# A change to a kernel

A Trainium2 kernel in raw Bass for eight cores. Each change is traced through the code before it is run; then its result is given, and at the end why.

## The inputs

From the reference program:

~~~python
D_MODEL = 2048
BATCH = 4
SEQ = 2048
DEPTH = 1
DEC_BATCH = 128
DEC_SEQ = 8
PAST_LEN = 16384
POOL_WINDOWS = (2, 4, 8, 16)
POOL_MAX = 16
D_POOL = D_MODEL // 2
POOL_GROUP = D_POOL // 4
POOL_OUT_GROUP = D_MODEL // 4
N_HEADS = 8
DK = 128
DV = 256
D_QK = N_HEADS * DK
D_V = N_HEADS * DV
RET_CHUNK = 128
ROPE_BASE = 10000.0
D_FF = 5632
CONV_K = 3
EPS = 1e-6
IN_SPLITS = (D_POOL, D_QK, D_QK, D_V, D_V, D_MODEL, D_MODEL)
N_IN = sum(IN_SPLITS)
def setup_inputs(seed: int = 0) -> dict:
    key = jax.random.key(seed)
    ks = jax.random.split(key, 20)
    f32 = jnp.float32
    nrm = lambda k, s: jax.random.normal(k, s, f32)
    return {
        "x_prompt": nrm(ks[0], (BATCH, SEQ, D_MODEL)),
        "x_sample": nrm(ks[1], (DEC_BATCH, DEC_SEQ, D_MODEL)),
        "state_pool": nrm(ks[2], (DEC_BATCH, POOL_MAX - 1, D_POOL)),
        "state_ret": 0.1 * nrm(ks[3], (DEC_BATCH, N_HEADS, DK, DV)),
        "state_conv": nrm(ks[4], (DEC_BATCH, CONV_K - 1, 2 * D_FF)),
        "g_pre_mix": 1.0 + 0.02 * nrm(ks[5], (D_MODEL,)),
        "w_in": nrm(ks[6], (D_MODEL, N_IN)) * D_MODEL ** -0.5,
        "w_pool": nrm(ks[7], (4, POOL_GROUP, POOL_OUT_GROUP)) * POOL_GROUP ** -0.5,
        "pool_scale": 1.0 + 0.1 * nrm(ks[8], (D_MODEL,)),
        "gn_gain": 1.0 + 0.02 * nrm(ks[9], (D_V,)),
        "w_out": nrm(ks[10], (D_MODEL, D_MODEL)) * D_MODEL ** -0.5,
        "g_post_mix": 1.0 + 0.02 * nrm(ks[11], (D_MODEL,)),
        "g_pre_ffn": 1.0 + 0.02 * nrm(ks[12], (D_MODEL,)),
        "w_up": nrm(ks[13], (D_MODEL, 2 * D_FF)) * D_MODEL ** -0.5,
        "conv_w": nrm(ks[14], (CONV_K, 2 * D_FF)) * CONV_K ** -0.5,
        "conv_b": 0.01 * nrm(ks[15], (2 * D_FF,)),
        "w_down": nrm(ks[16], (D_FF, D_MODEL)) * D_FF ** -0.5,
        "g_post_ffn": 1.0 + 0.02 * nrm(ks[17], (D_MODEL,)),
    }
~~~

## The kernel

This version passes the check below. Parts that the changes do not touch are left out, as marked.

~~~python
from contextlib import ExitStack
import numpy as np
import concourse.bass as bass
import concourse.mybir as mybir
from concourse.bass_utils import run_bass_kernel_spmd
F32 = mybir.dt.float32
BF16 = mybir.dt.bfloat16
AF = mybir.ActivationFunctionType
ALU = mybir.AluOpType
D = 2048
NIN = 11264
DFF = 5632
H = 8
DK = 128
DV = 256
EPS = 1e-6
NJ = 44
NCORES = 8
GAMMA = [1.0 - 2.0 ** (-5.0 - h) for h in range(H)]
GC_P = [g ** 128 for g in GAMMA]
GC_S = [g ** 8 for g in GAMMA]
CTX, SMP = 0, 9
LOOP = [9, 0, 1, 2, 3, 4, 5, 6, 7, 8]
NF = 1154
SUB = [(0, 386), (386, 770), (770, 1154)]
ROW = 1186
NCV = 1184
class Sem:
    def __init__(self, handle):
        self.h = handle
        self.value = {}
        self.count = 0
    def up(self, key=None, n=1):
        self.count += n
        if key is not None:
            self.value[key] = self.count
        return n
    def at(self, key, numbering):
        return self.value.get(key, 0) if numbering else self.value[key]
class Nothing:
    def __getattr__(self, name):
        return lambda *a, **k: self
class Program:
    def __init__(self, engine, numbering):
        self.engine = engine
        self.numbering = numbering
        self.met = {}
    def wait_ge(self, sem, key):
        self.reach(sem, sem.at(key, self.numbering))
    def wait_own(self, sem):
        self.reach(sem, sem.count)
    def reach(self, sem, v):
        if v > self.met.get(sem, 0):
            self.met[sem] = v
            self.engine.wait_ge(sem.h, v)
def bc(ap, pos, n):
    dims = [list(d) for d in ap.ap]
    dims.insert(1 + pos, [0, n])
    return bass.AP(ap.tensor, ap.offset, dims)
def cols_of(ti):
    return (0, 2) if ti == CTX else (2 + 128 * (ti - 1), 2 + 128 * ti)
def hp_steps():
    steps = []
    cast, seq = [0], [0]
    def sample(k):
        for _ in range(k):
            if cast[0] < 16:
                steps.append(("cast", cast[0]))
                cast[0] += 1
            if seq[0] < 16 and cast[0] > min(seq[0] + 2, 15):
                steps.append(("seq", seq[0]))
                seq[0] += 1
                if seq[0] == 16:
                    steps.append(("so", 0))
    for n in range(10):
        steps.append(("qk", n))
        if n >= 1:
            steps.append(("tr", n - 1))
        if n >= 2:
            sample(1)
# ... lines 81 to 112 left out
HP_STEPS = hp_steps()
TA_AFTER = {1: 0, 2: 1, 4: 2, 5: 3, 7: 4, 8: 5, 10: 6, 11: 7, 13: 8, 14: 9}
UNITS = [(0, 0), (0, 1), (1, 0), (1, 1), (2, 0), "h2", (2, 1), (0, 2), (1, 2), (2, 2)]
UNITS += [(u, c) for u in range(3, 2 * NJ) for c in range(3)]
UP_BANKS = [0, 1, 2, 3, 6, 7, 4, 5]
DOWN_GROUPS = [[[0, 1, 2, 3, 4], [5, 6, 7, 8]], [[0, 1, 2], [3, 4, 5], [6, 7, 8]], [[0, 1, 2], [3, 4, 5], [6, 7, 8]],
               [[0, 1, 2], [3], [4], [5], [6], [7], [8]]]
def ot_bank(n):
    return 4 if n == 0 else 3 if n >= 8 else 2
def down_slot(i):
    return (i + 10) % 16
def build_program():
    nc = bass.Bass("TRN2", target_bir_lowering=False)
    def din(name, shape):
        return nc.dram_tensor(name, list(shape), F32, kind="ExternalInput").ap()
    def dout(name, shape):
        return nc.dram_tensor(name, list(shape), F32, kind="ExternalOutput").ap()
# ... lines 130 to 133 left out
    sr = din("sr", [16, H, DK, DV])
# ... lines 135 to 151 left out
    x1d = nc.dram_tensor("x1d", [9, 128, D], F32).ap()
    fgd = nc.dram_tensor("fgd", [9, 128, 1536], F32).ap()
# ... lines 154 to 159 left out
    nr_s = dout("nr_s", [16, H, DK, DV])
    es = ExitStack()
    with es:
        A = {}
        def place(base, limit, *parts):
            o = base
            for name, nbytes in parts:
                A[name] = o
                o += (nbytes + 31) // 32 * 32
            assert o <= limit, (parts[0][0], o, limit)
            return o
        B_HT, B_MT, B_MISC, B_W, B_F, TOTAL = 0, 40960, 77888, 143936, 209472, 212800
# ... lines 172 to 177 left out
        place(A["G"], B_F, ("x0", 8192), ("x1", 8192), ("x2", 8192))
        place(B_MISC, B_W, ("t1", 2048), ("t2", 2048), ("cs", 5120), ("htok", 28672), ("kp", 14336), ("cs0", 3584),
              ("xa0", 4096), ("xa1", 4096))
        place(A["htok"], B_W, ("mask0", 2048), ("mask1", 2048), ("u", 5120), ("zT", 4640), ("Rf", 2048), ("Rbf", 1024),
              ("qk0", 1024), ("qk1", 1024), ("qkT0", 1024), ("qkT1", 1024), ("v0", 1024), ("v1", 1024), ("vS", 1024),
              ("STm0", 512), ("STm1", 512), ("kpp0", 512), ("kpp1", 512), ("kS", 512), ("on0", 1024), ("on1", 1024),
              ("uo", 1024), ("bands", 2560), ("wpool", 2048), ("qTm", 8192), ("st", 8192), ("Rb", 4096),
              ("kppm", 1024), ("spare", 544))
        place(A["st"], B_W, ("sret", 4 * NF), ("sr", 4 * NF), ("sa", 4 * NF))
        place(B_MISC, B_W, ("bx0", 8192), ("bx1", 8192), ("yg", 8192), ("bb0", 4096), ("bb1", 4096), ("GB", 8192))
        place(B_W - 16384, B_W, ("UT", 16384))
        place(B_MT, B_W, ("actT", NJ * 2304))
        place(B_W, B_F, ("UP", 24576), ("ur0", 4 * ROW), ("ur1", 4 * ROW), ("ur2", 4 * ROW), ("cv0", 4 * NCV),
# ... lines 191 to 196 left out
        arena = es.enter_context(nc.sbuf_tensor("arena", [128, TOTAL // 4], F32))
        ps = es.enter_context(nc.psum_tensor("ps", [128, 4096], F32))
        def V(name, nbytes, dt=F32, pat=None, boff=0, **kw):
            o = A[name] + boff
            ap = arena[:, o // 4:(o + nbytes) // 4]
            if dt == BF16:
                ap = ap.bitcast(BF16)
            if pat:
                ap = ap.rearrange(pat, **kw)
            return ap
        def PSf(b0, nb=1):
            return ps[:, b0 * 512:(b0 + nb) * 512]
        def PSb(b0, nb=1):
            return ps[:, b0 * 512:(b0 + nb) * 512].bitcast(BF16)
        def PH(half):
            return ps[:, half * 256:(half + 1) * 256]
        def S(name):
            return Sem(es.enter_context(nc.semaphore(name)))
        p_tr, p_k, p_M, p_qk, p_v, p_u, p_R, p_att, p_g, p_out, p_h2, p_up, p_dn = map(S, (
            "p_tr", "p_k", "p_M", "p_qk", "p_v", "p_u", "p_R", "p_att", "p_g", "p_out", "p_h2", "p_up", "p_dn"))
        v_nrm, v_hT, v_rot0, v_M, v_rot, v_st, v_gn, v_uo, v_m, v_b, v_h2, v_cv, v_dn = map(S, (
            "v_nrm", "v_hT", "v_rot0", "v_M", "v_rot", "v_st", "v_gn", "v_uo", "v_m", "v_b", "v_h2", "v_cv", "v_dn"))
        a_nrm, a_M, a_v, a_u, a_kpp, a_T, a_st, a_gn, a_z, a_cast, a_sg, a_b, a_cv, a_gl, a_dn = map(S, (
            "a_nrm", "a_M", "a_v", "a_u", "a_kpp", "a_T", "a_st", "a_gn", "a_z", "a_cast", "a_sg", "a_b", "a_cv",
            "a_gl", "a_dn"))
# ... lines 222 to 224 left out
        d_x = [S("d_x%d" % i) for i in range(3)]
        d_wk = [[S("d_wk%d_%d" % (b, h)) for h in range(2)] for b in range(2)]
        d_qk = [S("d_qk%d" % i) for i in range(2)]
        d_v = [S("d_v%d" % i) for i in range(2)]
        d_g = [S("d_g%d" % i) for i in range(6)]
        d_mask = [S("d_mask%d" % i) for i in range(2)]
        d_st = [S("d_st%d" % i) for i in range(4)]
        d_sto = [S("d_sto%d" % i) for i in range(4)]
        d_wo = [S("d_wo%d" % i) for i in range(16)]
        d_bx = [S("d_bx%d" % i) for i in range(2)]
        d_x1 = [S("d_x1%d" % i) for i in range(2)]
        d_ut = [S("d_ut%d" % i) for i in range(2)]
        d_up = [S("d_up%d" % i) for i in range(3)]
        d_dn = [S("d_dn%d" % i) for i in range(16)]
# ... lines 239 to 257 left out
        rowmask = tab[:, 64:80]
# ... lines 259 to 265 left out
        WK = [V(("QK", "Vw")[b], 16384, BF16, "p (k n) -> p k n", k=16) for b in range(2)]
        QK = V("QK", 16384, BF16, "p (k n) -> p k n", k=16)
        Vw = V("Vw", 16384, BF16, "p (k n) -> p k n", k=16)
        Uw = V("Uw", 8192, BF16, "p (k n) -> p k n", k=16)
        G = [V("G", 4096, BF16, "p (k n) -> p k n", boff=4096 * i, k=16) for i in range(6)]
        WO = V("WO", 65536, BF16, "p (k n) -> p k n", k=16)
# ... lines 272 to 285 left out
        qkT = [V("qkT%d" % i, 1024, BF16, "p (h n) -> p h n", h=4) for i in range(2)]
# ... lines 287 to 290 left out
        kS = V("kS", 512, BF16, "p (h n) -> p h n", h=2)
        on = [V("on%d" % i, 1024, BF16) for i in range(2)]
        onS = V("kppm", 1024, BF16)
        uo = V("uo", 1024)
        bands = V("bands", 1024, BF16, "p (b n) -> p b n", b=4)
        bandh = V("bands", 512, BF16, "p (a n) -> p a n", boff=1024, a=2)
        spb = V("bands", 1024, BF16, "p (a n) -> p a n", boff=1536, a=2)
        wpool = V("wpool", 2048, BF16, "p (k n) -> p k n", k=2)
        qTm = V("qTm", 8192, BF16, "p (h n) -> p h n", h=2)
        Rs = [V("st", 2048, F32, "p (h v) -> p h v", boff=2048 * i, h=2) for i in range(4)]
        Rb = [V("Rb", 1024, BF16, "p (h v) -> p h v", boff=1024 * i, h=2) for i in range(4)]
        kppm = [V("kppm", 512, BF16, "p (h n) -> p h n", boff=512 * i, h=2) for i in range(2)]
        sret, sgr, sga = (V(nm, 4 * NF) for nm in ("sret", "sr", "sa"))
        bx = [V("bx%d" % i, 8192) for i in range(2)]
        yg = V("yg", 8192)
        bb = [V("bb%d" % i, 4096, BF16) for i in range(2)]
        GB = V("GB", 8192)
        UT = [V("UT", 8192, BF16, "p (k n) -> p k n", boff=8192 * i, k=16) for i in range(2)]
        UP = [V("UP", 8192, BF16, "p (k n) -> p k n", boff=8192 * i, k=16) for i in range(3)]
# ... lines 310 to 313 left out
        DS = [V("hT", 4096, BF16, "p (k n) -> p k n", boff=4096 * i, k=4) for i in range(10)]
        DS += [V("UP", 4096, BF16, "p (k n) -> p k n", boff=4096 * i, k=4) for i in range(6)]
        GD = V("GD", 8192)
# ... lines 317 to 319 left out
        dx = [V("dx%d" % i, 8192) for i in range(2)]
        def flat(ap):
            return ap.rearrange("p k n -> p (k n)")
        def xsrc(ti):
            if ti == SMP:
                return xs
            return xall[(7 + ti) * 128:(8 + ti) * 128, :]
        def is_smp(n):
            return 1 if n == 0 else 0
        def gate_no(fc, wh, c):
            return 12 * fc + 3 * wh + c
        def tensor_program(e, w):
            freed = {}
            def claim(*halves):
                for hf in halves:
                    for dep in freed.get(hf, ()):
                        w.wait_ge(*dep)
            def release(halves, *deps):
                for hf in halves:
                    freed[hf] = deps
            def transpose_x(idx):
                pb = 4 + 2 * (idx % 2)
                src = htok[idx] if idx < 7 else xa[idx % 2]
                w.wait_ge(a_nrm, ("h", idx))
                claim(*range(2 * pb, 2 * pb + 4))
                pv = PSb(pb, 2)
                for kc in range(16):
                    ins = e.transpose(out=pv[:, kc * 128:(kc + 1) * 128], in_=src[:, kc * 128:(kc + 1) * 128],
                                      identity=identb)
                ins.then_inc(p_tr.h, p_tr.up(idx))
                release(range(2 * pb, 2 * pb + 4), (v_hT, idx))
            def k_proj(blk, t):
                bank = (7 * blk + t) % 4
                w.wait_ge(v_hT, t)
                claim(2 * bank, 2 * bank + 1)
                for kc in range(16):
                    w.wait_ge(d_wk[blk][kc // 8], "all")
                    ins = e.matmul(PSf(bank), lhsT=hT0[:, kc, t * 128:(t + 1) * 128], rhs=WK[blk][:, kc, :],
                                   start=(kc == 0), stop=(kc == 15))
                ins.then_inc(p_k.h, p_k.up((blk, t)))
                release((2 * bank, 2 * bank + 1), (v_rot0, (blk, t)))
# ... lines 361 to 383 left out
            for hp in range(4):
                for step, n in HP_STEPS:
# ... lines 386 to 440 left out
                    elif step == "o":
                        w.wait_ge(v_st, ("S", hp, n))
                        w.wait_ge(a_v, (hp, n))
                        w.wait_ge(a_st, rbf_key)
                        claim(10, 11)
                        for h in range(2):
                            e.matmul(PH(10 + h), lhsT=STm[n % 2][:, h, :], rhs=vb[n % 2][:, h * 256:(h + 1) * 256],
                                     start=True, stop=False)
                            ins = e.matmul(PH(10 + h), lhsT=qkT[n % 2][:, h, :], rhs=Rbf[:, h, :], start=False,
                                           stop=True)
                        ins.then_inc(p_att.h, p_att.up(("o", hp, n)))
                        release((10, 11), (a_gn, (hp, n)))
                        w.wait_ge(a_kpp, (hp, n))
                        claim(12, 13)
                        for h in range(2):
                            ins = e.matmul(PH(12 + h), lhsT=kpp[n % 2][:, h, :], rhs=vb[n % 2][:, h * 256:(h + 1) * 256],
                                           start=True, stop=True)
                        ins.then_inc(p_att.h, p_att.up(("kv", hp, n)))
                        release((12, 13), (v_st, ("R", hp, n)))
                        rbf_key = ("R", hp, n)
                    elif step == "z":
# ... lines 462 to 465 left out
                        for cc in range(2):
# ... lines 467 to 476 left out
                            else:
                                e.matmul(pz[:, cc, :], lhsT=u[ti][:, ch], rhs=bands[:, 0 if ti == 1 else 1, :],
                                         start=True, stop=False)
                                ins = e.matmul(pz[:, cc, :], lhsT=u[ti - 1][:, ch], rhs=bands[:, 2, :], start=False,
                                               stop=True)
                        ins.then_inc(p_att.h, p_att.up(("z", hp, n)))
                        release((6, 7), (a_z, (hp, n)))
                    elif step == "ot":
# ... lines 485 to 489 left out
                        for c in range(4):
                            ins = e.transpose(out=pv[:, c * 128:(c + 1) * 128], in_=src[:, c * 128:(c + 1) * 128],
                                              identity=identb)
                        ins.then_inc(p_att.h, p_att.up(("ot", hp, n)))
                        release((2 * ob, 2 * ob + 1), (a_T, ("ot", hp, n)))
                    elif step == "sv":
                        w.wait_ge(v_st, ("S", hp, 0))
                        w.wait_ge(a_v, (hp, 0))
                        claim(14, 15)
                        for h in range(2):
                            ins = e.matmul(PH(14 + h), lhsT=STm[0][:, h, :], rhs=vS[:, h * 256:(h + 1) * 256],
                                           start=(h == 0), stop=False, skip_group_check=True)
                        ins.then_inc(p_att.h, p_att.up(("sv", hp)))
                    elif step == "seq":
                        s = n
                        w.wait_ge(v_st, ("qTm", hp))
                        w.wait_ge(a_cast, (hp, s))
                        for h in range(2):
                            ins = e.matmul(PH(14 + h), lhsT=qTm[:, h, s * 128:(s + 1) * 128], rhs=Rb[s % 4][:, h, :],
                                           start=False, stop=(s == 15), skip_group_check=True)
                        ins.then_inc(p_att.h, p_att.up(("qR", hp, s)))
                        w.wait_ge(v_st, ("km", hp, s))
                        claim(8, 9)
                        for h in range(2):
                            ins = e.matmul(PH(8 + h), lhsT=kppm[s % 2][:, h, :], rhs=vS[:, h * 256:(h + 1) * 256],
                                           start=True, stop=True)
                        ins.then_inc(p_att.h, p_att.up(("skv", hp, s)))
                        release((8, 9), (v_st, ("Rs", hp, s)))
                    elif step == "so":
# ... lines 519 to 547 left out
            def transpose_h2(t):
                pb = 4 * (t % 2)
                nr = 2 if t == CTX else 128
                w.wait_ge(a_b, ("xb", t))
                claim(*range(2 * pb, 2 * pb + 4))
                pv = PSb(pb, 2)
                for kc in range(16):
                    ins = e.transpose(out=pv[:, kc * 128:kc * 128 + nr], in_=bb[t % 2][0:nr, kc * 128:(kc + 1) * 128],
                                      identity=identb[0:nr, 0:nr])
                ins.then_inc(p_h2.h, p_h2.up(t))
                release(range(2 * pb, 2 * pb + 4), (v_h2, t))
# ... lines 559 to 615 left out
        RD = D ** -0.5
        def scalar_program(e, w):
# ... lines 618 to 642 left out
            def deviation(hp, n):
                b = gns[n % 2]
                w.wait_ge(v_gn, ("var", hp, n))
                e.activation(out=b[:, 16:18], in_=b[:, 16:18], func=AF.Sqrt, scale=1.0, bias=0.0).then_inc(
                    a_gn.h, a_gn.up(("sd", hp, n)))
            def normalise(hp, n, half):
                w.wait_ge(v_gn, ("rs", hp, n))
                dst = onS if n == 0 else on[n % 2]
                b = gns[n % 2]
                for h in range(2):
                    e.activation(out=dst[:, h * 256:(h + 1) * 256], in_=PH(half + h), func=AF.Identity,
                                 scale=b[:, 16 + h:17 + h], bias=b[:, 18 + h:19 + h]).then_inc(
                        a_gn.h, a_gn.up((hp, n)))
            for hp in range(4):
                for step, n in HP_STEPS:
                    ti = LOOP[n] if isinstance(n, int) and n < 10 else None
                    if step == "vb":
                        w.wait_ge(p_v, (hp, n))
                        e.copy(out=vS if n == 0 else vb[n % 2], in_=PSf(1)).then_inc(a_v.h, a_v.up((hp, n)))
                    elif step == "u":
                        w.wait_ge(p_u, (hp, n))
                        e.copy(out=u[ti], in_=PH(4)).then_inc(a_u.h, a_u.up((hp, n)))
                    elif step == "R":
                        w.wait_ge(v_st, ("R0", hp))
                        e.copy(out=Rbf, in_=Rf).then_inc(a_st.h, a_st.up(("R0", hp)))
                    elif step == "tr":
                        w.wait_ge(v_rot, (hp, n))
                        dst = kS if n == 0 else kpp[n % 2]
                        for h in range(2):
                            e.activation(out=dst[:, h, :], in_=qk[n % 2][:, 2 + h, :], func=AF.Copy,
                                         scale=zeta[:, is_smp(n), 2 * hp + h:2 * hp + h + 1]).then_inc(
                                a_kpp.h, a_kpp.up((hp, n)))
                        w.wait_ge(p_att, ("tr", hp, n))
                        e.copy(out=qkT[n % 2], in_=PH(6).bitcast(BF16).rearrange("p (h n) -> p h n", h=4)).then_inc(
                            a_T.h, a_T.up(("tr", hp, n)))
                    elif step == "o":
                        deviation(hp, n)
                        if n < 9:
                            w.wait_ge(v_st, ("R", hp, n))
                            e.copy(out=Rbf, in_=Rf).then_inc(a_st.h, a_st.up(("R", hp, n)))
                        normalise(hp, n, 10)
                    elif step == "so":
                        deviation(hp, 0)
                        normalise(hp, 0, 14)
                    elif step == "z":
                        w.wait_ge(p_att, ("z", hp, n))
                        c0, c1 = cols_of(ti)
                        e.copy(out=zT[:, :, c0:c1], in_=PH(6).rearrange("p (c n) -> p c n", c=2)[:, :, 0:c1 - c0]
                               ).then_inc(a_z.h, a_z.up((hp, n)))
                    elif step == "ot":
                        w.wait_ge(p_att, ("ot", hp, n))
                        c0, c1 = cols_of(ti)
                        pv = PH(2 * ot_bank(n)).bitcast(BF16).rearrange("p (c n) -> p c n", c=4)
                        e.copy(out=mT[:, 4 * hp:4 * hp + 4, c0:c1], in_=pv[:, :, 128 - (c1 - c0):128]).then_inc(
                            a_T.h, a_T.up(("ot", hp, n)))
                    elif step == "cast":
                        w.wait_ge(d_st[n % 4], (hp, n))
                        if n >= 4:
                            w.wait_ge(p_att, ("qR", hp, n - 4))
                        e.copy(out=Rb[n % 4], in_=Rs[n % 4]).then_inc(a_cast.h, a_cast.up((hp, n)))
                    elif step == "g":
                        fc, wh, c = n
                        c0, c1 = SUB[c]
                        bank = (0, 1, 2, 7)[gate_no(fc, wh, c) % 4]
                        if fc == 0 and wh == 0 and c == 0:
                            for b in range(4):
                                w.wait_ge(d_sto[b], (hp, 12 + b))
                            w.wait_ge(v_st, ("Rs", hp, 15))
                            w.wait_own(a_gn)
                            w.wait_own(a_cast)
                        if c == 0 and fc > 0:
                            w.wait_ge(v_m, ("m", hp, fc - 1))
                        w.wait_ge(p_g, (hp, fc, wh, c))
# ... lines 716 to 746 left out
            def gelu(j):
                w.wait_ge(v_cv, ("c", 2 * j + 1))
                e.activation(out=cv[(2 * j + 1) % 3], in_=cv[(2 * j + 1) % 3], func=AF.Gelu_apprx_tanh).then_inc(
                    a_gl.h, a_gl.up(j))
            k = 0
            for item in UNITS:
# ... lines 753 to 769 left out
                if c == 0:
                    e.copy(out=uu[:, 0:386], in_=pb[:, 0:386]).then_inc(a_cv.h, a_cv.up())
                    e.activation(out=cc[:, 0:384], in_=pb[:, 2:386], func=AF.Identity, scale=w2, bias=bb_).then_inc(
                        a_cv.h, a_cv.up((un, c)))
# ... lines 774 to 808 left out
        def vector_program(e, w):
            def root(idx):
                rs = stat[:, 2 * idx + 1:2 * idx + 2]
                w.wait_ge(a_nrm, ("sd", idx))
                e.reciprocal(out=rs, in_=rs).then_inc(v_nrm.h, v_nrm.up(idx))
            def evict_x(idx):
                pb = 4 + 2 * (idx % 2)
                c0 = (idx if idx < 7 else LOOP[idx - 7]) * 128
                w.wait_ge(p_tr, idx)
                e.tensor_tensor(out=(hT0 if idx < 7 else hT)[:, :, c0:c0 + 128],
                                in0=PSb(pb, 2).rearrange("p (k n) -> p k n", k=16), in1=bc(gT[:, 0, :], 1, 128),
                                op=ALU.mult).then_inc(v_hT.h, v_hT.up(idx))
            def turn(src, cs, sem):
                w.wait_own(sem)
                e.tensor_tensor(out=V("t1", 2048, F32, "p (g d) -> p g d", g=8),
                                in0=src.rearrange("p (g d) -> p g d", g=8), in1=bc(cs[:, 0:64], 0, 8),
                                op=ALU.mult).then_inc(sem.h, sem.up())
                sv = src.rearrange("p (h d) -> p h d", h=4)
                sinb = bc(cs[:, 64:128], 0, 4)
                e.scalar_tensor_tensor(out=t2[:, :, 0:64], in0=sv[:, :, 64:128], scalar=-1.0, in1=sinb, op0=ALU.mult,
                                       op1=ALU.mult).then_inc(sem.h, sem.up())
                e.tensor_tensor(out=t2[:, :, 64:128], in0=sv[:, :, 0:64], in1=sinb, op=ALU.mult).then_inc(
                    sem.h, sem.up())
                w.wait_own(sem)
            def rotary0(blk, t):
                w.wait_ge(p_k, (blk, t))
                turn(PSf((7 * blk + t) % 4), cs0[:, t, :], v_rot0)
                e.tensor_tensor(out=t1, in0=t1, in1=t2, op=ALU.add).then_inc(v_rot0.h, v_rot0.up())
                w.wait_own(v_rot0)
                e.tensor_tensor(out=kp[t][:, blk * 512:(blk + 1) * 512].rearrange("p (h d) -> p h d", h=4), in0=t1,
                                in1=bc(dtab[:, t, 4 * blk:4 * blk + 4], 1, 128), op=ALU.mult).then_inc(
                    v_rot0.h, v_rot0.up((blk, t)))
# ... lines 841 to 854 left out
            for fc in range(16):
# ... lines 856 to 858 left out
                e.tensor_scalar(out=Mall[:, 2:4, fc * 256:(fc + 1) * 256],
                                in0=PSf(2 * (fc % 2) + 1).rearrange("p (q n) -> p q n", q=2),
                                scalar1=gT[:, 0, fc:fc + 1], scalar2=None, op0=ALU.mult).then_inc(
                    v_M.h, v_M.up(fc))
                if fc in TA_AFTER:
                    evict_x(7 + TA_AFTER[fc])
            def stats(hp, n, key, half):
                b = gns[n % 2]
                w.wait_ge(p_att, key)
                if gn_last[n % 2] is not None:
                    w.wait_ge(a_gn, gn_last[n % 2])
                gn_last[n % 2] = (hp, n)
                w.wait_own(v_gn)
                for h in range(2):
                    e.bn_stats(out=b[:, 6 * h:6 * h + 6], in_=PH(half + h)).then_inc(v_gn.h, v_gn.up())
                w.wait_own(v_gn)
                for h in range(2):
                    e.bn_aggr(out=b[:, 12 + 2 * h:14 + 2 * h], in_=b[:, 6 * h:6 * h + 6]).then_inc(v_gn.h, v_gn.up())
                w.wait_own(v_gn)
                mv = b[:, 12:16].rearrange("p (h c) -> p h c", c=2)
                e.tensor_tensor(out=b[:, 16:18], in0=mv[:, :, 1], in1=epsd[:, is_smp(n), 2 * hp:2 * hp + 2],
                                op=ALU.add).then_inc(v_gn.h, v_gn.up(("var", hp, n)))
            def scales(hp, n):
                b = gns[n % 2]
                mv = b[:, 12:16].rearrange("p (h c) -> p h c", c=2)
                w.wait_ge(a_gn, ("sd", hp, n))
                e.reciprocal(out=b[:, 16:18], in_=b[:, 16:18]).then_inc(v_gn.h, v_gn.up())
                w.wait_own(v_gn)
                e.scalar_tensor_tensor(out=b[:, 18:20], in0=mv[:, :, 0], scalar=-1.0, in1=b[:, 16:18], op0=ALU.mult,
                                       op1=ALU.mult).then_inc(v_gn.h, v_gn.up(("rs", hp, n)))
# ... lines 889 to 892 left out
            w.wait_ge(p_tr, 16)
            e.memset(qTm, 0.0).then_inc(v_st.h, v_st.up("zero"))
            w.wait_ge(d_cs, "all")
            for hp in range(4):
                for step, n in HP_STEPS:
# ... lines 898 to 905 left out
                    elif step == "u" and n in (0, 9):
                        w.wait_ge(a_u, (hp, n))
                        if (hp, n) != (0, 0):
                            w.wait_ge(d_np, (hp, 0) if n == 9 else (hp - 1, 9))
                        e.tensor_copy(out=uo, in_=PH(4)).then_inc(v_uo.h, v_uo.up((hp, n)))
                    elif step == "R":
                        w.wait_ge(p_R, hp)
                        if hp > 0:
                            w.wait_ge(d_nr, hp - 1)
                        w.wait_own(v_st)
                        e.tensor_copy(out=Rf, in_=PSf(6).rearrange("p (h v) -> p h v", h=2)).then_inc(
                            v_st.h, v_st.up(("R0", hp)))
                    elif step == "tr" and n == 0:
                        w.wait_ge(a_T, ("tr", hp, 0))
                        w.wait_ge(v_st, "zero")
                        for h in range(2):
                            base = qTm[:, h, :]
                            diag = bass.AP(base.tensor, base.offset, [list(base.ap[0]), [136, 16], [1, 8]])
                            e.tensor_copy(out=diag, in_=qkT[0][:, h, :].rearrange("p (s c) -> p s c", s=16)).then_inc(
                                v_st.h, v_st.up(("qTm", hp)))
                    elif step == "sc":
                        w.wait_ge(p_att, ("sc", hp, n))
                        w.wait_ge(d_mask[hp % 2], hp)
                        e.tensor_tensor(out=STm[n % 2], in0=PH(6).rearrange("p (h n) -> p h n", h=2),
                                        in1=mask[hp % 2][:, is_smp(n)], op=ALU.mult).then_inc(
                            v_st.h, v_st.up(("S", hp, n)))
                    elif step == "o":
                        stats(hp, n, ("o", hp, n), 10)
                        w.wait_ge(p_att, ("kv", hp, n))
                        w.wait_ge(a_st, ("R", hp, n - 1) if n > 1 else ("R0", hp))
                        w.wait_ge(v_st, ("R", hp, n - 1) if n > 1 else ("R0", hp))
                        for h in range(2):
                            e.scalar_tensor_tensor(out=Rf[:, h, :], in0=Rf[:, h, :], scalar=GC_P[2 * hp + h],
                                                   in1=PH(12 + h), op0=ALU.mult, op1=ALU.add).then_inc(
                                v_st.h, v_st.up(("R", hp, n)))
                        scales(hp, n)
                    elif step == "cast":
                        w.wait_ge(a_kpp, (hp, 0))
                        if n >= 2:
                            w.wait_ge(p_att, ("skv", hp, n - 2))
                        elif hp > 0:
                            w.wait_own(v_m)
                        e.tensor_scalar(out=kppm[n % 2], in0=kS, scalar1=rowmask[:, n:n + 1], scalar2=None,
                                        op0=ALU.mult).then_inc(v_st.h, v_st.up(("km", hp, n)))
                    elif step == "seq":
                        w.wait_ge(p_att, ("skv", hp, n))
                        w.wait_ge(a_cast, (hp, n))
                        for h in range(2):
                            e.scalar_tensor_tensor(out=Rs[n % 4][:, h, :], in0=Rs[n % 4][:, h, :],
                                                   scalar=GC_S[2 * hp + h], in1=PH(8 + h), op0=ALU.mult,
                                                   op1=ALU.add).then_inc(v_st.h, v_st.up(("Rs", hp, n)))
                    elif step == "so":
                        stats(hp, 0, ("qR", hp, 15), 14)
                        scales(hp, 0)
                    elif step == "g" and n[1] == 0:
                        fc, wh, c = n
                        c0, c1 = SUB[c]
                        bank = (0, 1, 2, 7)[gate_no(fc, wh, c) % 4]
                        w.wait_ge(a_sg, (hp, fc, 0, c))
# ... lines 965 to 991 left out
            def evict_h2(t):
                pb = 4 * (t % 2)
                nr = 2 if t == CTX else 128
                c0, c1 = cols_of(t)
                w.wait_ge(p_h2, t)
                e.tensor_tensor(out=h2T[:, :, c0:c1], in0=PSb(pb, 2).rearrange("p (k n) -> p k n", k=16)[:, :, 0:nr],
                                in1=bc(gT[:, 1, :], 1, nr), op=ALU.mult).then_inc(v_h2.h, v_h2.up(t))
            w.wait_own(v_m)
            w.wait_own(v_gn)
            w.wait_own(v_st)
            w.wait_own(v_rot)
            w.wait_ge(d_np, "all")
# ... lines 1004 to 1025 left out
            def history(un):
                jidx = un // 2 + NJ * (un % 2)
                w.wait_own(v_cv)
                e.tensor_copy(out=ur[un % 3][:, 1026:1186].rearrange("p (s c) -> p s c", s=16)[:, :, 0:2],
                              in_=scT[:, jidx, 0:32].rearrange("p (s c) -> p s c", s=16)).then_inc(
                    v_cv.h, v_cv.up(("h", un)))
# ... lines 1032 to 1105 left out
            def gates(hp, i):
                if hp > 0 or i >= 6:
                    w.wait_ge(p_g, (hp, (i - 6) // 3, (i - 6) % 3, 2) if i >= 6 else
                              (hp - 1, (i + 6) // 3, (i + 6) % 3, 2))
                e.dma_start(out=flat(G[i % 6]), in_=wg_in[hp, i]).then_inc(d_g[i % 6].h, d_g[i % 6].up((hp, i), 16))
            def load_qk(hp, h):
                w.wait_ge(p_qk, (hp - 1, 9)) if hp else w.wait_ge(p_k, (0, 6))
                e.dma_start(out=flat(QK)[:, h * 4096:(h + 1) * 4096], in_=wqk_in[hp, h]).then_inc(
                    d_qk[h].h, d_qk[h].up(hp, 16))
            def load_v(hp, h):
                w.wait_ge(p_v, (hp - 1, 9)) if hp else w.wait_ge(p_k, (1, 6))
                e.dma_start(out=flat(Vw)[:, h * 4096:(h + 1) * 4096], in_=wv_in[hp, h]).then_inc(
                    d_v[h].h, d_v[h].up(hp, 16))
            def load_u(hp):
                if hp:
                    w.wait_ge(p_u, (hp - 1, 9))
                e.dma_start(out=flat(Uw), in_=wu_in[hp]).then_inc(d_u.h, d_u.up(hp, 16))
            def load_wo(kc):
                if kc < 4:
                    w.wait_ge(p_qk, (3, 9))
                elif kc < 8:
                    w.wait_ge(p_v, (3, 9))
                elif kc < 10:
                    w.wait_ge(p_u, (3, 9))
                else:
                    w.wait_ge(p_g, (3, (kc - 4) // 3, (kc - 4) % 3, 2))
                e.dma_start(out=WO[:, kc, :], in_=wo_in[kc]).then_inc(d_wo[kc].h, d_wo[kc].up("all", 16))
# ... lines 1133 to 1171 left out
            def load_up(j):
                if j < 2:
                    w.wait_ge(v_m, ("m", 3, 3))
                    e.dma_start(out=flat(UT[j]), in_=wup_in[j]).then_inc(d_ut[j].h, d_ut[j].up(j, 16))
                    return
                if j < 5:
                    w.wait_ge(p_out, 9)
                else:
                    w.wait_ge(p_up, (2 * (j - 3) + 1, 2))
                e.dma_start(out=flat(UP[(j - 2) % 3]), in_=wup_in[j]).then_inc(
                    d_up[(j - 2) % 3].h, d_up[(j - 2) % 3].up(j, 16))
            def load_down(i):
                slot = down_slot(i)
                if i < 6:
                    w.wait_ge(p_up, (2 * (41 + i // 2) + 1, 2))
                elif i < 16:
                    w.wait_ge(p_up, (2 * NJ - 1, 2))
                else:
                    w.wait_ge(p_dn, ("pc", i - 16))
                e.dma_start(out=flat(DS[slot]), in_=wdn_in[i // 11, i % 11]).then_inc(
                    d_dn[slot].h, d_dn[slot].up(i, 16))
# ... lines 1193 to 1196 left out
        def sync_program(e, w):
            def load_x(idx):
                src = xall[idx * 128:(idx + 1) * 128, :] if idx < 7 else xsrc(LOOP[idx - 7])
                if idx >= 3:
                    w.wait_ge(a_nrm, ("h", idx - 3))
                e.dma_start(out=xf[idx % 3], in_=src).then_inc(d_x[idx % 3].h, d_x[idx % 3].up(idx, 16))
# ... lines 1203 to 1206 left out
            e.dma_start(out=cs0, in_=cs_in[0:7].rearrange("t p c -> p t c")).then_inc(d_cs0.h, d_cs0.up("all", 16))
            e.dma_start(out=cst[:, 0, :], in_=cs_in[16]).then_inc(d_cs.h, d_cs.up(None, 16))
            e.dma_start(out=cst[:, 1:10, :], in_=cs_in[7:16].rearrange("t p c -> p t c")).then_inc(
                d_cs.h, d_cs.up("all", 16))
            for idx in range(3, 17):
                load_x(idx)
            e.dma_start(out=np_s[:, 0:7, :], in_=spraw[:, 8:15, :]).then_inc(d_misc.h, d_misc.up("all", 16))
            w.wait_ge(p_M, (15, 1))
            e.dma_start(out=mask[0], in_=mask_in[0].rearrange("p (a h n) -> p a h n", a=2, h=2)).then_inc(
                d_mask[0].h, d_mask[0].up(0, 16))
            def load_state(hp, s):
                if hp > 0 and s < 4:
                    w.wait_ge(v_m, ("m", hp - 1, 3))
                if s >= 4:
                    w.wait_ge(d_sto[s % 4], (hp, s - 4))
                e.dma_start(out=Rs[s % 4], in_=sr[s, 2 * hp:2 * hp + 2].rearrange("h d v -> d h v")).then_inc(
                    d_st[s % 4].h, d_st[s % 4].up((hp, s), 16))
            for hp in range(4):
                if hp < 3:
                    if hp > 0:
                        w.wait_ge(v_st, ("S", hp - 1, 9))
                    e.dma_start(out=mask[(hp + 1) % 2],
                                in_=mask_in[hp + 1].rearrange("p (a h n) -> p a h n", a=2, h=2)).then_inc(
                        d_mask[(hp + 1) % 2].h, d_mask[(hp + 1) % 2].up(hp + 1, 16))
                for s in range(4):
                    load_state(hp, s)
                w.wait_ge(v_uo, (hp, 0))
                e.dma_start(out=np_s[:, 7:15, hp * 256:(hp + 1) * 256], in_=uo).then_inc(
                    d_np.h, d_np.up((hp, 0), 16))
                for s in range(16):
                    w.wait_ge(v_st, ("Rs", hp, s))
                    e.dma_start(out=nr_s[s, 2 * hp:2 * hp + 2].rearrange("h d v -> d h v"), in_=Rs[s % 4]).then_inc(
                        d_sto[s % 4].h, d_sto[s % 4].up((hp, s), 16))
                    if s >= 1 and s + 3 < 16:
                        load_state(hp, s + 3)
                w.wait_ge(v_uo, (hp, 9))
                e.dma_start(out=np_p[:, hp * 256:(hp + 1) * 256], in_=uo[113:128, :]).then_inc(
                    d_np.h, d_np.up((hp, 9), 16))
                w.wait_ge(v_st, ("R", hp, 9))
                e.dma_start(out=nr_p[2 * hp:2 * hp + 2].rearrange("h d v -> d h v"), in_=Rf).then_inc(
                    d_nr.h, d_nr.up(hp, 16))
            d_np.value["all"] = d_np.count
            def load_bx(t):
                nr = 2 if t == CTX else 128
                if t >= 2:
                    w.wait_ge(a_b, ("xb", t - 2))
                    if t >= 3:
                        w.wait_ge(d_x1[t % 2], t - 2)
                e.dma_start(out=bx[t % 2][0:nr, :], in_=xsrc(t)[128 - nr:128, :]).then_inc(
                    d_bx[t % 2].h, d_bx[t % 2].up(t, 16))
# ... lines 1257 to 1273 left out
            def load_final(t):
                if t >= 2:
                    w.wait_ge(d_y[t % 2], t - 2)
                elif t == 1:
                    w.wait_ge(p_dn, ("pc", 31))
                else:
                    w.wait_ge(d_nc, "all")
                w.wait_ge(d_x1[(t + 1) % 2], t + 1)
                e.dma_start(out=dx[t % 2], in_=x1d[t]).then_inc(d_dx[t % 2].h, d_dx[t % 2].up(t, 16))
                w.wait_ge(d_fg[t % 3], 18 + t)
                e.dma_start(out=fx[t % 2][:, 0:1536], in_=fgd[t]).then_inc(d_fx[t % 2].h, d_fx[t % 2].up(t, 16))
# ... lines 1285 to 1308 left out
        def _(e):
            tensor_program(e, Program(e, False))
        @block.scalar
        def _(e):
            scalar_program(e, Program(e, False))
        @block.vector
        def _(e):
            vector_program(e, Program(e, False))
        @block.gpsimd
        def _(e):
            gpsimd_program(e, Program(e, False))
        @block.sync
        def _(e):
            sync_program(e, Program(e, False))
    return nc
_NC_CACHE = {}
# ... lines 1325 to 1328 left out
    rowmask = (r[:, None] // 8 == np.arange(16)[None, :]).astype(np.float64)
# ... lines 1330 to 1342 left out
def _bands(pos0):
    W = (2, 4, 8, 16)
# ... lines 1345 to 1363 left out
def _cs_table(pos):
    half = DK // 2
    theta = (np.float32(10000.0) ** (-np.arange(half, dtype=np.float32) / np.float32(half))).astype(np.float32)
    ang = pos.astype(np.float32)[:, None] * theta[None, :]
    return np.concatenate([np.cos(ang), np.sin(ang)], axis=1).astype(np.float32)
def _rows_by_partition(w):
    return w.reshape(16, 128, w.shape[1]).transpose(1, 0, 2)
def kernel(x_prompt, x_sample, state_pool, state_ret, state_conv,
# ... lines 1372 to 1374 left out
    A_ = lambda a: np.ascontiguousarray(np.asarray(a, dtype=f32))
# ... lines 1376 to 1425 left out
        bands, bandh = band_cache[half]
# ... lines 1427 to 1441 left out
    R = res.results
# ... lines 1443 to 1464 left out
~~~

## The check

Each version is built for the chip and then run in the instruction-level simulator with its race detector on. The run must end, and the outputs must be finite and agree with the reference within bounds. A version can fail by a data race, a semaphore race, a deadlock, NaN or inf, wrong values, a read of memory that it has not written, or a refusal by the build. The simulator fills memory that was never written with NaN and refuses most reads of bytes that still belong to an earlier tile.

## Change 1, to the kernel above

~~~diff
--- before.py
+++ after.py
@@ -67,11 +67,13 @@
             if cast[0] < 16:
                 steps.append(("cast", cast[0]))
                 cast[0] += 1
-            if seq[0] < 16 and cast[0] > min(seq[0] + 2, 15):
+                if cast[0] % 4 == 0:
+                    steps.append(("qR", cast[0] // 4 - 1))
+            if seq[0] < 16 and cast[0] >= min(4 * (seq[0] // 4) + 4, 16):
                 steps.append(("seq", seq[0]))
                 seq[0] += 1
-                if seq[0] == 16:
-                    steps.append(("so", 0))
+        if seq[0] == 16 and ("so", 0) not in steps:
+            steps.append(("so", 0))
     for n in range(10):
         steps.append(("qk", n))
         if n >= 1:
@@ -117,6 +119,8 @@
 UP_BANKS = [0, 1, 2, 3, 6, 7, 4, 5]
 DOWN_GROUPS = [[[0, 1, 2, 3, 4], [5, 6, 7, 8]], [[0, 1, 2], [3, 4, 5], [6, 7, 8]], [[0, 1, 2], [3, 4, 5], [6, 7, 8]],
                [[0, 1, 2], [3], [4], [5], [6], [7], [8]]]
+def seq_no(k):
+    return 4 * (k % 4) + k // 4
 def ot_bank(n):
     return 4 if n == 0 else 3 if n >= 8 else 2
 def down_slot(i):
@@ -181,7 +185,7 @@
         place(A["htok"], B_W, ("mask0", 2048), ("mask1", 2048), ("u", 5120), ("zT", 4640), ("Rf", 2048), ("Rbf", 1024),
               ("qk0", 1024), ("qk1", 1024), ("qkT0", 1024), ("qkT1", 1024), ("v0", 1024), ("v1", 1024), ("vS", 1024),
               ("STm0", 512), ("STm1", 512), ("kpp0", 512), ("kpp1", 512), ("kS", 512), ("on0", 1024), ("on1", 1024),
-              ("uo", 1024), ("bands", 2560), ("wpool", 2048), ("qTm", 8192), ("st", 8192), ("Rb", 4096),
+              ("uo", 1024), ("bands", 2560), ("wpool", 2048), ("qTm", 2048), ("st", 8192), ("Rb", 4096),
               ("kppm", 1024), ("spare", 544))
         place(A["st"], B_W, ("sret", 4 * NF), ("sr", 4 * NF), ("sa", 4 * NF))
         place(B_MISC, B_W, ("bx0", 8192), ("bx1", 8192), ("yg", 8192), ("bb0", 4096), ("bb1", 4096), ("GB", 8192))
@@ -296,7 +300,7 @@
         bandh = V("bands", 512, BF16, "p (a n) -> p a n", boff=1024, a=2)
         spb = V("bands", 1024, BF16, "p (a n) -> p a n", boff=1536, a=2)
         wpool = V("wpool", 2048, BF16, "p (k n) -> p k n", k=2)
-        qTm = V("qTm", 8192, BF16, "p (h n) -> p h n", h=2)
+        qTm = V("qTm", 2048, BF16, "p (h n) -> p h n", h=2)
         Rs = [V("st", 2048, F32, "p (h v) -> p h v", boff=2048 * i, h=2) for i in range(4)]
         Rb = [V("Rb", 1024, BF16, "p (h v) -> p h v", boff=1024 * i, h=2) for i in range(4)]
         kppm = [V("kppm", 512, BF16, "p (h n) -> p h n", boff=512 * i, h=2) for i in range(2)]
@@ -500,14 +504,18 @@
                             ins = e.matmul(PH(14 + h), lhsT=STm[0][:, h, :], rhs=vS[:, h * 256:(h + 1) * 256],
                                            start=(h == 0), stop=False, skip_group_check=True)
                         ins.then_inc(p_att.h, p_att.up(("sv", hp)))
+                    elif step == "qR":
+                        w.wait_ge(v_st, ("qTm", hp))
+                        w.wait_ge(a_cast, (hp, 4 * n + 3))
+                        for h in range(2):
+                            for g in range(4):
+                                s = seq_no(4 * n + g)
+                                ins = e.matmul(PH(14 + h)[32 * g:32 * g + 32, :], lhsT=qTm[:, h, s * 32:(s + 1) * 32],
+                                               rhs=Rb[g][:, h, :], start=False, stop=(n == 3), skip_group_check=True,
+                                               tile_position=(0, 32 * g))
+                        ins.then_inc(p_att.h, p_att.up(("qR", hp, n)))
                     elif step == "seq":
                         s = n
-                        w.wait_ge(v_st, ("qTm", hp))
-                        w.wait_ge(a_cast, (hp, s))
-                        for h in range(2):
-                            ins = e.matmul(PH(14 + h), lhsT=qTm[:, h, s * 128:(s + 1) * 128], rhs=Rb[s % 4][:, h, :],
-                                           start=False, stop=(s == 15), skip_group_check=True)
-                        ins.then_inc(p_att.h, p_att.up(("qR", hp, s)))
                         w.wait_ge(v_st, ("km", hp, s))
                         claim(8, 9)
                         for h in range(2):
@@ -698,7 +706,7 @@
                     elif step == "cast":
                         w.wait_ge(d_st[n % 4], (hp, n))
                         if n >= 4:
-                            w.wait_ge(p_att, ("qR", hp, n - 4))
+                            w.wait_ge(p_att, ("qR", hp, n // 4 - 1))
                         e.copy(out=Rb[n % 4], in_=Rs[n % 4]).then_inc(a_cast.h, a_cast.up((hp, n)))
                     elif step == "g":
                         fc, wh, c = n
@@ -920,8 +928,9 @@
                         w.wait_ge(v_st, "zero")
                         for h in range(2):
                             base = qTm[:, h, :]
-                            diag = bass.AP(base.tensor, base.offset, [list(base.ap[0]), [136, 16], [1, 8]])
-                            e.tensor_copy(out=diag, in_=qkT[0][:, h, :].rearrange("p (s c) -> p s c", s=16)).then_inc(
+                            diag = bass.AP(base.tensor, base.offset, [list(base.ap[0]), [128, 4], [40, 4], [1, 8]])
+                            e.tensor_copy(out=diag, in_=qkT[0][:, h, :].rearrange("p (g s c) -> p g s c", g=4, s=4)
+                                          ).then_inc(
                                 v_st.h, v_st.up(("qTm", hp)))
                     elif step == "sc":
                         w.wait_ge(p_att, ("sc", hp, n))
@@ -945,7 +954,7 @@
                             w.wait_ge(p_att, ("skv", hp, n - 2))
                         elif hp > 0:
                             w.wait_own(v_m)
-                        e.tensor_scalar(out=kppm[n % 2], in0=kS, scalar1=rowmask[:, n:n + 1], scalar2=None,
+                        e.tensor_scalar(out=kppm[n % 2], in0=kS, scalar1=rowmask[:, seq_no(n):seq_no(n) + 1], scalar2=None,
                                         op0=ALU.mult).then_inc(v_st.h, v_st.up(("km", hp, n)))
                     elif step == "seq":
                         w.wait_ge(p_att, ("skv", hp, n))
@@ -955,7 +964,7 @@
                                                    scalar=GC_S[2 * hp + h], in1=PH(8 + h), op0=ALU.mult,
                                                    op1=ALU.add).then_inc(v_st.h, v_st.up(("Rs", hp, n)))
                     elif step == "so":
-                        stats(hp, 0, ("qR", hp, 15), 14)
+                        stats(hp, 0, ("qR", hp, 3), 14)
                         scales(hp, 0)
                     elif step == "g" and n[1] == 0:
                         fc, wh, c = n
@@ -1219,7 +1228,7 @@
                     w.wait_ge(v_m, ("m", hp - 1, 3))
                 if s >= 4:
                     w.wait_ge(d_sto[s % 4], (hp, s - 4))
-                e.dma_start(out=Rs[s % 4], in_=sr[s, 2 * hp:2 * hp + 2].rearrange("h d v -> d h v")).then_inc(
+                e.dma_start(out=Rs[s % 4], in_=sr[seq_no(s), 2 * hp:2 * hp + 2].rearrange("h d v -> d h v")).then_inc(
                     d_st[s % 4].h, d_st[s % 4].up((hp, s), 16))
             for hp in range(4):
                 if hp < 3:
@@ -1235,7 +1244,7 @@
                     d_np.h, d_np.up((hp, 0), 16))
                 for s in range(16):
                     w.wait_ge(v_st, ("Rs", hp, s))
-                    e.dma_start(out=nr_s[s, 2 * hp:2 * hp + 2].rearrange("h d v -> d h v"), in_=Rs[s % 4]).then_inc(
+                    e.dma_start(out=nr_s[seq_no(s), 2 * hp:2 * hp + 2].rearrange("h d v -> d h v"), in_=Rs[s % 4]).then_inc(
                         d_sto[s % 4].h, d_sto[s % 4].up((hp, s), 16))
                     if s >= 1 and s + 3 < 16:
                         load_state(hp, s + 3)
~~~

### Trace

**Step 1. The diff, hunk by hunk.**
- `hp_steps`: a new step `("qR", n)` after every fourth cast, a new threshold for `seq`, and `so` appended after the loop.
- `seq_no(k) = 4*(k%4) + k//4`, new.
- `place`: `qTm` shrinks from 8192 to 2048 bytes, and the view follows.
- Tensor: the inter-chunk product leaves `seq` for `qR`, as 32-column tiles into halves 14 and 15 (bank 7).
- Scalar `cast`: the wait key becomes `("qR", hp, n // 4 - 1)`.
- Vector `tr`: new diagonal pattern. `cast`: the `rowmask` column is permuted. `so`: the key becomes `("qR", hp, 3)`.
- Sync: `sr` and `nr_s` rows are permuted through `seq_no`.

**Step 2. Does the permutation agree everywhere?** `seq_no(4n+g)` gives 4g+n: k=0,1,2,3 yields 0,4,8,12; k=6 yields 9; k=15 yields 15. Sequence 4g+n owns token rows 32g+8n to 32g+8n+7, so it lies in quadrant g, which matches `PH(14 + h)[32 * g:32 * g + 32, :]`. Load, store, row mask and `lhsT` all use the same function. The buffers `Rs[k % 4]` and `Rb[g]` keep the loop index, and k%4 equals g. Consistent.

**Step 3. Is the diagonal right?** Steps `[128, 4], [40, 4], [1, 8]`: s=4g+j starts at 128g+40j = 32s+8j. Within block s the eight values sit at columns 8j to 8j+7, which are the row offsets of sequence s in its quadrant. The last element is 3·128+3·40+7 = 511, the end of a 512-element head row; two heads of bf16 are 2048 bytes. Source and destination are both [128, 4, 4, 8]. The rest is zeroed once by `e.memset(qTm, 0.0)`, and the same positions are rewritten for each hp. This closes.

**Step 4. Is accumulation in bank 7 sound with column tiles?** `sv` has `start=(h == 0)`: h=0 clears the bank's bits and writes half 14, and h=1 overwrites half 15 and sets its bits. The `qR` matmuls use `start=False`, so they add in every quadrant. The Trainium skill's PSUM page states that different column tiles may access one bank at once on disjoint partitions. All four tiles use row position 0 with K=128, and the output partitions 0, 32, 64 and 96 match the tile positions. No fault appears.

**Step 5. What is the new step order?** Running `sample` by iteration, with `cast[0]` incremented before both tests:
- Iterations 1 to 3: cast 0, cast 1, cast 2. The threshold for `seq[0]=0` is min(4, 16) = 4, so no `seq` is appended.
- Iteration 4: cast 3, qR 0, seq 0.
- Iteration 5: cast 4, seq 1. Iteration 6: cast 5, seq 2. Iteration 7: cast 6, seq 3.
- Iteration 8: cast 7, qR 1, seq 4.
- Iteration 16: cast 15, qR 3, seq 12. Iterations 17 to 19: seq 13, 14, 15, then `so`.

In the old order, iteration 3 gave cast 2 and seq 0. The distance from cast to seq was two; now it is three. How often the hidden lines call `sample` is not shown, but the relative order of these steps does not depend on it.

**Step 6. Does the two-buffer `kppm` still fit a distance of three?** Vector `cast` has `if n >= 2: w.wait_ge(p_att, ("skv", hp, n - 2))`, unchanged. At cast 3, Vector therefore waits for skv 1. In the old order cast 3 came after seq 0 and before seq 1; the new order puts cast 3 before seq 0 as well.

Who gives skv 1? It is Tensor's `seq` 1. Its waits are `w.wait_ge(v_st, ("km", hp, 1))`, already produced by cast 1, and `claim(8, 9)`. Tensor's `seq` 0 ended with `release((8, 9), (v_st, ("Rs", hp, s)))`, so this claim waits for Rs 0. Should a hidden step claim halves 8 or 9 in between, that step itself would wait for Rs 0.

Who gives Rs 0? It is Vector's `seq` 0, whose increment is `v_st.up(("Rs", hp, n))`. In Vector's program that step follows cast 3.

The cycle for hp=0 is: Vector at cast 3 waits for skv 1; Tensor's seq 1 waits for Rs 0; Rs 0 stands behind cast 3 in Vector's own stream. The counts cannot be met by other increments, since `p_att` is raised only in Tensor's program and its target is the count reached by skv 1; `v_st` likewise is raised only by Vector and its target includes Rs 0. `met` cannot skip the wait, because no earlier wait of Vector had a target as high as skv 1.

**Step 7. Could it stop even earlier, at cast 2?** Cast 2 waits for skv 0. Tensor's seq 0 follows qR 0, which waits for `a_cast` of 3 and for `qTm`. If steps between cast 2 and seq 0 make Tensor wait for work that stands behind cast 2 in Vector's stream, as `o` might through `w.wait_ge(v_st, ("S", hp, n))`, the stop comes there. The order of those steps is in the omitted part of `hp_steps`, so only the possibility is noted; the outcome is the same kind.

**Step 8. Do the state loads follow the grouping?** `qR` 1 needs `w.wait_ge(a_cast, (hp, 7))`. Scalar's cast 7 waits for `d_st[3]` of (hp, 7). Sync issues that load by `if s >= 1 and s + 3 < 16: load_state(hp, s + 3)` in trip s=4, after `w.wait_ge(v_st, ("Rs", hp, 4))`. Rs 4 needs skv 4, and Tensor's seq 4 follows qR 1. This is a second closed cycle: qR 1, cast 7, load 7, Rs 4, skv 4, qR 1. Even with Step 6 out of the way, the run could not pass it.

**Step 9. Remaining places.** Casts 4 to 7 wait for qR 0 before overwriting `Rb[0..3]`, whose last readers are in qR 0. The key `n // 4 - 1` gives 0 for 4 to 7 and 2 for 12 to 15, as it should. Vector's update of `Rs` waits for `a_cast` of the same index, so the cast has read it. `so` reads bank 7 after qR 3, the last writer. Those waits are whole.

**Step 10. Weighing.** The data layout, masks and accumulation trace out right. The schedule does not: Step 6 is a cycle of semaphore waits on every schedule, met in the first head pair, and Step 8 is a second one. Neither rests on omitted lines. No earlier race or build refusal was found; the operands are legal so far as the printed lines show. The forecast is that the run will stop with Vector, Tensor and then the other queues waiting for ever.

Verdict before the run: it deadlocks (chance of passing: 3 in 100).

### Result

The version deadlocked.

~~~text
DeadlockException: Deadlock detected!
simulate(): machine quiescent with 5 timeline(s) still parked — deadlock:
  Core 0: PE waits for DVE, DVE waits for PE.
  Core 0: PE is stuck at I-1133 (EventSemaphore, just before kernel.py:522): v_st (Sem118) is 11 and must be >= 14. DVE I-17333 (TensorScalarPtr, kernel.py:957) would add 1, but comes 1 instruction after I-17332, where DVE is stuck; 305 more instructions would add to it.
  Core 0: DVE is stuck at I-17332 (EventSemaphore, just before kernel.py:957): p_att (Sem107) is 14 and must be >= 15. PE I-1135 (Matmult, kernel.py:522) would add 1, but comes 2 instructions after I-1133, where PE is stuck; 301 more instructions would add to it.
  Core 0: PL is stuck at I-20229 (EventSemaphore, just before kernel.py:1122): p_qk (Sem103) is 4 and must be >= 10. PE I-1185 (Matmult, kernel.py:396) would add 1, but comes 52 instructions after I-1133, where PE is stuck; 35 more instructions would add to it.
  Core 0: ACT is stuck at I-14386 (EventSemaphore, just before kernel.py:710): d_st0 (Sem173) is 16 and must be >= 32. SP I-20574 (DMACopy, kernel.py:1231) would add 16, but comes 5 instructions after I-20569, where SP is stuck; 14 more instructions would add to it.
  Core 0: SP is stuck at I-20569 (EventSemaphore, just before kernel.py:1247): v_st (Sem118) is 11 and must be >= 14. DVE I-17333 (TensorScalarPtr, kernel.py:957) would add 1, but comes 1 instruction after I-17332, where DVE is stuck; 305 more instructions would add to it.
~~~

## Trying a fix

Step 6 found it: DVE's `p_att` 14 of 15 is skv 1 awaited at cast 3; PE's `v_st` 11 of 14 is Rs 0. The new `seq` threshold is the fault. Seq n-2 must directly follow cast n and any qR; this also places seq 4 before qR 1, opening Step 8.

~~~diff
--- before.py
+++ after.py
@@ -70,5 +70,5 @@
                 if cast[0] % 4 == 0:
                     steps.append(("qR", cast[0] // 4 - 1))
-            if seq[0] < 16 and cast[0] >= min(4 * (seq[0] // 4) + 4, 16):
+            if seq[0] < 16 and cast[0] > min(seq[0] + 2, 15):
                 steps.append(("seq", seq[0]))
                 seq[0] += 1
~~~

Seq 0 now precedes cast 3, so Rs 0 is ready when skv 1 is awaited. Load 7 follows Rs 4, whose skv 4 now precedes qR 1. The grouped products read `Rb`, which casts 4 to 7 still guard, so updating `Rs` earlier is harmless. The remaining risks are left-out steps and numerical or race faults in qR 1 to 3, which the stop hid; the traced permutation and bank flags make them unlikely. Chance of passing: 90 in 100.

The patched version passed the check.

The run confirms that both cycles are gone and that the hidden remainder is clean in the simulator; the patched version was not run on a chip. The patch cures the fault. It gives up the change's delay of `seq` until four casts are listed; grouped `qR`, the column tiles and the small `qTm` stay. "Seq n-2 must directly follow cast n" is too strong: Vector's `seq` n-3 has to precede its cast n.

## Why change 1 failed

The rule comes from the code: each engine runs its own instructions in order, so a wait may not depend on work behind it in the same stream. `kppm` has two buffers, and in Vector's order `seq` n-3 has to stand before cast n, because skv n-2 needs Rs n-3. The old threshold kept that order.

The second rule concerns the loads: a grouped `qR` needs all four casts, so no load of a group may wait for a `seq` that Tensor reaches only after that `qR`.

A chip would hang too: these are real semaphore waits, and the Trainium skill's hang page lists unsatisfiable waits as a cause.

The trace in hindsight. The forecast before the first run was right. Step 6 decided it, and named the very pair: cast 3 against `seq` 1, closed through Rs 0.

Step 7 rested on left-out lines and left open a stop at cast 2. The result settles that: PE waits for Rs 0 in `seq` 1, so skv 0 was done and DVE stood at cast 3.

Step 8's second cycle (`qR` 1, cast 7, load 7, Rs 4, skv 4) holds by the code, but the failing run stopped before it. The patched version lacks it: load 7 is still issued in trip s=4, after Rs 4, but `seq` 4 now precedes `qR` 1. Load 11 (s=8) and load 15 (s=12) likewise come in time, since `seq` 8 precedes `qR` 2 and `seq` 12 precedes `qR` 3.

To carry over. When a change lets one step run further ahead of the step that consumes it, recount every buffer ring between them: a wait of the form n - 2, or a load look-ahead of 3, must still point at work that can finish without anything that lies later in the waiting engine's own order.
